# A change to a kernel

A Trainium2 kernel in raw Bass. Each change is traced through the code before it is run; then its result is given, and at the end why.

## The inputs

From the reference program:

~~~python
D_MODEL = 1024
BATCH = 1
SEQ = 512
DEPTH = 1
DEC_BATCH = 8
DEC_SEQ = 1
PAST_LEN = 4096
PAGE_SIZE = 128
CHUNK = 128
A_HEADS = 8
A_HEAD_DIM = D_MODEL // A_HEADS
A_WIDTH = A_HEADS * A_HEAD_DIM
B_HEAD_DIM = 64
B_HEADS = D_MODEL // B_HEAD_DIM
B_WIDTH = B_HEADS * B_HEAD_DIM
W_LORA = 64
A_LORA = 64
G_LORA = 128
SHIFT_WIDTH = 3 * B_WIDTH + W_LORA + A_LORA + G_LORA
OFF_U = 0
OFF_V = A_WIDTH
OFF_SHIFT = 2 * A_WIDTH
OFF_GATE_A = OFF_SHIFT + SHIFT_WIDTH
OFF_GATE_B = OFF_GATE_A + D_MODEL
IN_COLS = OFF_GATE_B + D_MODEL
N_GROUPS = 4
EXPERTS_PER_GROUP = 8
N_EXPERTS = N_GROUPS * EXPERTS_PER_GROUP
TOP_K = 2
D_EXPERT = 256
RMS_EPS = 1e-6
LN_EPS = 1e-5
GN_EPS = 64e-5
kernel_name = 'hybrid_sgu_rwkv7_hmoe_step'
~~~

The reference program's inputs, by name, type and shape:

~~~text
x_prompt: float32 [1, 512, 1024]
x_sample: float32 [8, 1, 1024]
state_wkv: float32 [1, 8, 16, 64, 64]
state_shift: float32 [1, 8, 3328]
norm_mix_w: float32 [1, 1024]
w_in: float32 [1, 1024, 7424]
sgu_ln_w: float32 [1, 8, 128]
sgu_ln_b: float32 [1, 8, 128]
sgu_w_s: float32 [1, 8, 128, 128]
sgu_b: float32 [1, 8, 128]
rwkv_mu: float32 [1, 3328]
w_lora_up: float32 [1, 64, 1024]
w_bias: float32 [1, 1024]
a_lora_up: float32 [1, 64, 1024]
a_bias: float32 [1, 1024]
g_lora_up: float32 [1, 128, 1024]
k_k: float32 [1, 1024]
k_a: float32 [1, 1024]
r_k: float32 [1, 16, 64]
lnx_w: float32 [1, 16, 64]
lnx_b: float32 [1, 16, 64]
proj_a: float32 [1, 1024, 1024]
proj_b: float32 [1, 1024, 1024]
w_out: float32 [1, 1024, 1024]
norm_ffn_w: float32 [1, 1024]
router_group: float32 [1, 1024, 4]
router_group_bias: float32 [1, 4]
router_expert: float32 [1, 1024, 32]
router_expert_bias: float32 [1, 32]
moe_w_gate: float32 [1, 32, 1024, 256]
moe_w_up: float32 [1, 32, 1024, 256]
moe_w_down: float32 [1, 32, 256, 1024]
norm_final_w: float32 [1024]
~~~

## The kernel

This version passes the check below. Parts that the changes do not touch are left out, as marked.

~~~python
import math
from collections import namedtuple
from contextlib import ExitStack
import concourse.bass as bass
from concourse import mybir
F32 = mybir.dt.float32
I32 = mybir.dt.int32
ALU = mybir.AluOpType
ACT = mybir.ActivationFunctionType
AX = mybir.AxisListType
P = 128
D = 1024
NK = D // P
TP = 512
TS = 8
T = TP + TS
TH = T // 2
NT = TP // P
HD = 64
# ... lines 20 to 31 left out
NE = 32
# ... lines 33 to 35 left out
CAP = P // 2
SLOTS = 7
SPARE = 26 % SLOTS
DOWNS = 8
SPARE_D = NE % DOWNS
EXTRA = 2 * T // CAP
# ... lines 42 to 54 left out
    def __init__(self, eng, sem, base=0):
        self.eng, self.sem, self.n, self.base = eng, sem, 0, base
    def did(self, ins):
        ins.then_inc(self.sem, 1)
        self.n += 1
# ... lines 60 to 70 left out
        step.did(eng.scalar_tensor_tensor(out=t, in0=t, scalar=-0.5, in1=x, op0=ALU.mult, op1=ALU.mult))
        step.wait()
        step.did(eng.scalar_tensor_tensor(out=y, in0=t, scalar=1.5, in1=y, op0=ALU.add, op1=ALU.mult))
# ... lines 74 to 79 left out
    start, rows = VEC[name]
# ... lines 81 to 95 left out
        step.did(eng.affine_select(out=view, in_=view, compare_op=op, fill=fill, base=base,
                                   pattern=pattern, channel_multiplier=cm))
# ... lines 98 to 111 left out
        rows = m.causal[HD * half:HD * (half + 1), :]
# ... lines 113 to 132 left out
    step.did(eng.scalar_tensor_tensor(out=out, in0=diff[:, :], scalar=mu, in1=cols[:, 1:T + 1],
                                      op0=ALU.mult, op1=ALU.add))
    step.wait()
def first_rows(eng, m, pair, own, sem):
    other = slice(HD, P) if own.start == 0 else slice(0, HD)
    which = own.start // HD
    first = m.cum[own, pair, 0:CH]
# ... lines 140 to 142 left out
    eng.tensor_tensor(m.L[own, pair, which, 0:CH], m.kk[own, pair, 0:CH], first, ALU.mult).then_inc(sem, 1)
# ... lines 144 to 175 left out
    def do(ins):
        step.did(ins)
        step.wait()
# ... lines 179 to 187 left out
def product(eng, bank, w, x, first=True, last=True):
    for k in range(NK // 2):
        ins = eng.matmul(bank[:, 0:TH], w[:, k, :], x[:, k, :], start=(first and k == 0), stop=(last and k == NK // 2 - 1),
                         skip_group_check=True)
# ... lines 192 to 208 left out
def phase_inputs(nc, m, a):
    ctx, sb, ps, sem = open_phase(nc)
    with ctx:
# ... lines 212 to 214 left out
        before = [sb(f"rk_before{e}", [P, T]) for e in range(2)]
# ... lines 216 to 227 left out
        rows = m.k_flat[:, 0:P]
# ... lines 229 to 340 left out
        def _(eng):
            def turn_x(at, j):
# ... lines 343 to 347 left out
                for h in range(2):
                    if at >= 2:
                        eng.wait_ge(s_xe, 2 * (at - 2) + h + 1)
                    for k in range(4):
                        kk = 4 * h + k
# ... lines 353 to 447 left out
        def _(eng):
# ... lines 449 to 463 left out
            for j in range(2, NT):
                eng.activation(x_tile[j], x_tile[j], ACT.Copy, scale=rstd[:, j:j + 1]).then_inc(s_scaled_late, 1)
            def turned(s):
                eng.wait_ge(s_prod, 7 * s + 1)
                if s >= 2:
                    eng.wait_ge(s_mixed, 2 * (s - 2) + 2)
                eng.activation(cols[s % 2][0][:, late], bank_x[:, 0:TH], ACT.Copy).then_inc(s_t1, 1)
            for n in range(2):
                eng.wait_ge(s_lp, n + 1)
                eng.activation(split(xcols[:, n, 1:T + 1]), halves(psl[n]), ACT.Copy).then_inc(s_le, 1)
# ... lines 474 to 476 left out
                if n == 0:
                    eng.activation(m.lora_in[0:HD, :], xs[0:HD, 0, :], ACT.Tanh).then_inc(s_lora, 1)
                    eng.activation(m.lora_in[HD:P, :], xs[HD:P, 0, :], ACT.Copy).then_inc(s_lora, 1)
# ... lines 480 to 492 left out
            def kept_sums(p):
                eng.wait_ge(s_bo, p + 1)
                eng.activation(split(ta[p % 2][:, :]), halves(psz), ACT.Copy).then_inc(s_bo_read, 1)
# ... lines 496 to 521 left out
            def shifted(s, e):
                c = at_row(s % 3, s // 3 * 2 + e)
                mu, src = vec(m, "rwkv_mu")[:, c:c + 1], cols[s % 2][e]
# ... lines 525 to 531 left out
                eng.activation(before[e][:, 1:TP], src[:, 1:TP], ACT.Copy, scale=mu).then_inc(s_before, 1)
            def first_block(s):
                eng.wait_ge(s_prod, 7 * s + 3)
                eng.activation(cols[s % 2][0][:, early], bank_x[:, 0:TH], ACT.Copy).then_inc(s_xf, 1)
# ... lines 536 to 571 left out
        def _(eng):
# ... lines 573 to 578 left out
            def columns(at, j):
                n = P if j < NT else TS
                for h in range(2):
                    eng.wait_ge(s_xt, 2 * at + h + 1)
                    w = vec(m, "norm_mix_w")[:, 4 * h:4 * h + 4].unsqueeze(2).to_broadcast([P, 4, n])
                    src = psx[2 * (at % 2) + h][:, 0:4 * n].rearrange("p (k t) -> p k t", t=n)
                    eng.tensor_tensor(m.xT[:, 4 * h:4 * h + 4, j * P:j * P + n], src, w, ALU.mult).then_inc(s_xe, 1)
# ... lines 586 to 767 left out
def phase_chunks(nc, m, a):
    ctx, sb, ps, sem = open_phase(nc)
    with ctx:
# ... lines 771 to 782 left out
        bank = [[m.psv[:, 0], m.psv[:, 1], ps("ck_b02", [P, 512]), ps("ck_b03", [P, 512])],
                [ps(f"ck_b1{n}", [P, 512]) for n in range(4)]]
# ... lines 785 to 801 left out
        def b64(ap, at=0):
# ... lines 803 to 972 left out
        def _(eng):
# ... lines 974 to 981 left out
            for n, t in ((0, m.r), (2, m.k), (3, m.v), (4, m.kk), (5, m.br)):
                eng.activation(V[:, n, :].rearrange("p (b n) -> p b n", b=TS), t[:, :, TP:T].rearrange("p n b -> p b n"),
                               ACT.Copy).then_inc(s_lw, 1)
# ... lines 985 to 990 left out
            for c in range(NC):
                for g in range(G):
                    eng.wait_ge(s_zt[g], c + 1)
                    eng.activation(Z[:, grp(g), :], b64(bank[g][0]), ACT.Copy).then_inc(s_z1[g], 1)
                for g in range(G):
                    if c:
                        eng.wait_ge(s_st[g], c)
                        eng.wait_ge(s_y[g], c)
                        eng.activation(wv[lo, grp(g), 0, :], st[lo, grp(g), :], ACT.Copy).then_inc(s_s0[g], 1)
                for g in range(G):
                    eng.wait_ge(s_tk[g], c + 1)
                    eng.activation(bkt[:, grp(g), :], b4(bank[g][2]), ACT.Copy).then_inc(s_bkt[g], 1)
                eng.wait_ge(s_tb[1], c + 1)
                eng.activation(wv[hi, grp(1), 0, :], b64(bank[1][3])[hi], ACT.Copy).then_inc(s_v_e[1], 1)
                eng.activation(wv[lo, grp(1), 1, :], b64(bank[1][3])[lo], ACT.Copy).then_inc(s_v_e[1], 1)
                for lv in range(NL):
                    if lv < NL - 1:
                        for g in range(G):
                            eng.wait_ge(s_z[g], c * (NL - 1) + lv + 1)
                            eng.activation(Z[:, grp(g), :], b64(bank[g][2]), ACT.Copy).then_inc(s_z_e[g], 1)
                    if lv == 2:
                        for g in range(G):
                            eng.wait_ge(s_rhs[g], c + 1)
                            eng.activation(rh[:, grp(g), :], b64(bank[g][0]), ACT.Copy).then_inc(s_rh_e[g], 1)
                    for g in range(G):
                        eng.wait_ge(s_x[g], c * NL + lv + 1)
                        eng.activation(X[:, grp(g), :], b64(bank[g][3]), ACT.Copy).then_inc(s_x_e[g], 1)
                    if lv == 0 and c + 1 < NC:
                        exponentials(c + 1)
                    if lv == 3:
                        for g in range(G):
                            eng.wait_ge(s_ry[g], c + 1)
                            eng.activation(m.r[:, grp(g), tokens(c)], b64(bank[g][0], GP * HD), ACT.Copy).then_inc(s_rh_e[g], 1)
                for g in range(G):
                    eng.wait_ge(s_u[g], c + 1)
                    eng.activation(wv[lo, grp(g), 0, :], b64(bank[g][2])[lo], ACT.Copy).then_inc(s_u_e[g], 1)
            for g in range(G):
                eng.wait_ge(s_fin, g + 1)
                eng.activation(sto[:, grp(g), :], b4(bank[g][2])[0:HD], ACT.Copy).then_inc(s_sto, 1)
        @block.vector
        def _(eng):
            step = Steps(eng, s_step)
            def masked_n(c, g):
                eng.wait_ge(s_eo[g], c + 1)
                eng.tensor_tensor(mbs[c % 2][:, grp(g), :], b4(bank[g][0]),
                                  m.causal[:, :].unsqueeze(1).to_broadcast([P, GP, P]), ALU.mult).then_inc(s_mb[g], 1)
# ... lines 1037 to 1043 left out
            def new_state(c, g):
# ... lines 1045 to 1049 left out
                eng.tensor_tensor(st[:, grp(g), :], st[:, grp(g), :],
                                  running(c, CH, CH + 1)[:, grp(g), :].to_broadcast([P, GP, HD]), ALU.mult).then_inc(s_st[g], 1)
# ... lines 1052 to 1096 left out
        def _(eng):
            def with_diagonal(c, g):
                eng.wait_ge(s_mb[g], c + 1)
                eng.tensor_tensor(nb[:, grp(g), :], mbs[c % 2][:, grp(g), 0:CH],
                                  m.ident2[:, :].unsqueeze(1).to_broadcast([P, GP, CH]), ALU.add).then_inc(s_nb[g], 1)
# ... lines 1102 to 1104 left out
                eng.tensor_tensor(X[:, grp(g), :], nb[:, grp(g), :],
                                  m.levels[:, 0, :].unsqueeze(1).to_broadcast([P, GP, CH]), ALU.mult).then_inc(s_x1[g], 1)
# ... lines 1107 to 1155 left out
def phase_gating(nc, m, a):
    ctx, sb, ps, sem = open_phase(nc)
    with ctx:
# ... lines 1159 to 1197 left out
        def _(eng):
            for t, src in ((lnw, a["sgu_ln_w"]), (lnb, a["sgu_ln_b"])):
                eng.dma_start(t[:, :], row(src)).then_inc(s_row, 16)
# ... lines 1201 to 1290 left out
        def _(eng):
# ... lines 1292 to 1297 left out
            for h in range(NP + 1):
# ... lines 1299 to 1302 left out
                eng.activation(tile_a(h)[:, late], bank_x[:, 0:TH], ACT.Copy).then_inc(s_t1, 1)
# ... lines 1304 to 1312 left out
        def _(eng):
            step = Steps(eng, s_step)
            def do(ins):
                step.did(ins)
                step.wait()
# ... lines 1318 to 1337 left out
            def turned(c):
                return pst[:, c * P:(c + 1) * P] if c < NT else psx[0:TS, 0:P]
            def rows(c):
                return P if c < NT else TS
# ... lines 1342 to 1427 left out
def load_set(eng, m, a, i):
    kind, pair = GATES_AHEAD[i]
    stage_b, proj = pair >= NP // 2, kind == "branch"
    src = (a["proj_b"] if stage_b else a["proj_a"]) if proj else a["w_in"]
    first = (0 if proj else OFF_GB if stage_b else OFF_GA) + pair % (NP // 2) * 2 * P
    eng.dma_start(m.w_set[:, i % SETS], w_cols(src, slice(first, first + 2 * P))).then_inc(m.s_set[i % SETS], 16)
def phase_merge(nc, m, a):
    ctx, sb, ps, sem = open_phase(nc)
    with ctx:
# ... lines 1437 to 1449 left out
        turned, means, squares = psq[:, 0:HD], psq[:, HD:2 * HD], psq[:, 2 * HD:3 * HD]
        by_pair = lambda ap: ap.rearrange("p (n b) -> p n b", b=TS)
        (s_t1, s_sum, s_xg, s_xp, s_g, s_mul, s_mg, s_ws, s_m, s_yc, s_sq, s_v, s_var, s_l, s_og, s_ogs, s_ln, s_rs,
         s_yb, s_step, s_rows) = \
            (sem("m_" + n) for n in ("t1", "sum", "xg", "xp", "g", "mul", "mg", "ws", "m", "yc", "sq", "v", "var", "l",
# ... lines 1455 to 1589 left out
        def _(eng):
# ... lines 1591 to 1601 left out
            for i in range(1, n_sets):
# ... lines 1603 to 1610 left out
                eng.activation(dst[:, 0, late], bank_x[:, 0:TH], ACT.Copy).then_inc(s_t1, 1)
# ... lines 1612 to 1618 left out
                if p < NP:
# ... lines 1620 to 1622 left out
                    eng.activation(split(og[:, p % 3, :]), halves(psl), ACT.Copy).then_inc(s_og, 1)
                    eng.wait_ge(s_og, p + 1)
                    eng.activation(ogs[:, p, :], og[:, p % 3, TP:T], ACT.Copy).then_inc(s_ogs, 1)
# ... lines 1626 to 1640 left out
            def do(ins):
                step.did(ins)
                step.wait()
# ... lines 1644 to 1813 left out
def load_gate_up(eng, m, a, x, expert):
    for half, sem in enumerate(m.s_gate_up[x]):
        rows = slice(half * NK // 2, (half + 1) * NK // 2)
        for n, src in enumerate((a["moe_w_gate"], a["moe_w_up"])):
            eng.dma_start(m.wgu[x][:, n, rows, :],
                          src[0, bass.ds(expert, 1)].rearrange("a (p k) f -> p (a k) f", p=P)[:, rows, :]).then_inc(sem, 16)
def load_down(eng, m, a, x, expert):
# ... lines 1821 to 1827 stand in the diff
    ctx, sb, ps, sem = open_phase(nc)
    NTT = NT + 1
    NL = NG + NE
    with ctx:
# ... lines 1832 to 1836 left out
        xn = sb("tl_xn", [P, NTT, D])
# ... lines 1838 to 1851 left out
        member = sb("ro_member", [P, NTT, NE])
# ... lines 1853 to 1864 left out
        gidx = sb("ex_gidx", [P, NE // 2 + 1], I32)
        xidx = sb("ex_xidx", [P, EXTRA + 1], I32)
        sidx = sb("ex_sidx", [P, NE + EXTRA], I32)
        gidx_now = sb("ex_gidx_now", [P, 1], I32)
        sidx_now = sb("ex_sidx_now", [P, 1], I32)
# ... lines 1870 to 1877 stand in the diff
        psB = m.psv
        psT = ps("tl_psT", [P, 2, 512])
        psC = ps("tl_psC", [P, 2, 512])
        psr, psl = psC[:, 0, :], psC[:, 1, :]
        pso = (psA, psB)
        psg = (psA[:, 0, :], psA[:, 1, :])
        psd = (psB[:, 0, :], psB[:, 1, :])
        psh = psr
        ranks_of = psl[:, 0:(NTT + 1) * NE].rearrange("p (t e) -> p t e", e=NE)
        totals = psl[:, NTT * NE:(NTT + 1) * NE]
        lists, lists_rs = psl[:, 256:256 + NE], psl[:, 256 + NE:256 + 2 * NE]
# ... lines 1889 to 1892 left out
        xg = xn[:, 2:4, :]
        xgT = xn[:, 0:2, :].rearrange("p a (k s) -> p a k s", s=P)
        yo = xn[:, 4, :].rearrange("p (x c) -> p x c", x=2)
        slots, trial, marks = (t[:, NK * T - 2 * NE:NK * T] for t in m.wide)
        trial, marks = (t.rearrange("p (t e) -> p t e", e=NE) for t in (trial, marks))
# ... lines 1898 to 1905 stand in the diff
        work = to_x.rearrange("p (c t e) -> p c t e", c=2, e=NE)
        at_list_x = to_x.rearrange("p (c t q) -> p c t q", c=2, q=2 * EXTRA)
        as_slot = lambda flat: flat.rearrange("p (n k f) -> p n k f", n=2, f=DE)
# ... lines 1909 to 1916 left out
        square_out = {0: xn[:, 1, :], NT: xn[:, 1, :], 1: xn[:, 2, :], 2: xn[:, 3, :], 3: xnT_all[:, 0:D]}
# ... lines 1918 to 1920 left out
        (s_w, s_o, s_os, s_lo, s_x2, s_sq, s_ms, s_xn, s_t1, s_t2, s_ts, s_te, s_te2, s_tes, s_r, s_lg, s_rts, s_zero,
         s_step) = (sem("o_" + n) for n in ("w", "o", "os", "lo", "x2", "sq", "ms", "xn", "t1", "t2", "ts", "te", "te2",
                                            "tes", "r", "lg", "rts", "zero", "step"))
        s_io, s_mb, s_rank, s_pick, s_slot, s_tot, s_listed, s_need, s_over, s_listed_x, s_d, s_e, s_exp, s_passes = \
            (sem("g_" + n) for n in ("io", "mb", "rank", "pick", "slot", "tot", "listed", "need", "over", "listed_x", "d",
# ... lines 1926 to 1928 left out
        (s_list, s_list_x, s_t, s_xgT, s_gu, s_sg, s_h, s_ht, s_hte, s_down, s_yo, s_now, s_gate, s_gu_free, s_d_free) = \
            (sem("e_" + n) for n in ("list", "list_x", "t", "xgT", "gu", "sg", "h", "ht", "hte", "d", "yo", "now", "gate",
# ... lines 1931 to 1936 left out
        at = {j: i for i, j in enumerate(order)}
        nth_of = {j: i + 1 for i, j in enumerate(order)}
        groups = ((0, NT), (1, 2), (3,))
        halves_of = (slice(0, CAP), slice(CAP, P))
# ... lines 1941 to 1948 left out
        def _(eng):
# ... lines 1950 to 1956 left out
            eng.wait_ge(s_t2, nth_of[1])
            for j in range(2):
                eng.wait_ge(s_keep[j], 16)
            eng.wait_ge(s_xn, nth_of[1])
# ... lines 1961 to 1971 left out
            eng.wait_ge(s_xn, NTT)
            load_down(eng, m, a, 5, 5)
            for k in range(SLOTS, NE):
                eng.wait_ge(s_gu, k - SLOTS + 1)
# ... lines 1976 to 1998 left out
            for i, j in enumerate(final):
# ... lines 2000 to 2006 left out
        def _(eng):
            eng.iota(pr[:, :], [[-1, NE]], base=NE, channel_multiplier=0, allow_small_or_imprecise_dtypes=True).then_inc(s_io, 1)
            eng.iota(nth[:, :], [[1, EXTRA]], base=0, channel_multiplier=0, allow_small_or_imprecise_dtypes=True).then_inc(s_io, 1)
            eng.iota(slots, [[1, CAP]], base=0, channel_multiplier=0, allow_small_or_imprecise_dtypes=True).then_inc(s_io, 1)
            for j, i in at.items():
# ... lines 2012 to 2017 stand in the diff
                eng.indirect_dma_start(out=xg[:, p % 2, :], out_offset=None, in_=m.d_tok,
                                       in_offset=bass.IndirectOffsetOnAxis(ap=gidx[:, p:p + 1], axis=0),
                                       bounds_check=T - 1, oob_is_err=False).then_inc(s_in[p % 2], 16)
            def scatter(x, rows):
                eng.indirect_dma_start(out=m.d_y2, out_offset=bass.IndirectOffsetOnAxis(ap=rows, axis=0),
                                       in_=yo[:, x, :], in_offset=None, bounds_check=4 * PITCH - 1, oob_is_err=False)\
                   .then_inc(s_y[x], 16)
            def scatter_block(k):
                eng.wait_ge(s_yo, k + 1)
                scatter(k % 2, sidx[:, k:k + 1])
            for j in range(NTT):
                eng.wait_ge(s_tok[j], 16)
            eng.wait_ge(s_list, 1)
            eng.wait_ge(s_t, 1)
            gather(1)
# ... lines 2033 to 2041 stand in the diff
                        eng.wait_ge(s_list_x, 1)
# ... lines 2043 to 2055 stand in the diff
                eng.sem_inc(s_gate, 1)
                scatter(0, sidx_now[:, 0:1])
            eng.wait_ge(s_in[0], n * 16 + NE // 4 * 16)
        @code.tensor
        def _(eng):
            def out_part(j, part):
                w = w_parts[part]
                for h in range(2):
                    for k in range(NK // 2):
                        last = eng.matmul(pso[j % 2][:, h, :], m.mg[:, part * NK // 2 + k, j * P:(j + 1) * P],
                                          w[:, k, h * 512:(h + 1) * 512],
                                          start=(part == 0 and k == 0), stop=(part == 1 and k == NK // 2 - 1),
                                          skip_group_check=(j == 0))
                last.then_inc((s_lo, s_o)[part], 1)
            def out_sample():
                for part, w in enumerate(w_parts):
                    for k in range(NK // 2):
                        for q in range(4):
                            last = eng.matmul(psl[32 * q:32 * q + TS, 0:256], m.mg[:, part * NK // 2 + k, TP:T],
                                              w[:, k, q * 256:(q + 1) * 256], start=(part == 0 and k == 0),
                                              stop=(part == 1 and k == NK // 2 - 1), tile_position=(0, 32 * q),
                                              skip_group_check=True)
                last.then_inc(s_os, 1)
            def turn_tile(j):
                eng.wait_ge(s_x2, nth_of[j])
# ... lines 2081 to 2090 left out
            def turn_sample():
                eng.wait_ge(s_x2, nth_of[NT])
# ... lines 2093 to 2105 left out
            def rank_tile(j):
                n, i = size[j], at[j]
                return eng.matmul(ranks_of[:, i, :], m.below[0:n, :], member[0:n, i, :], start=(i == 0), stop=False,
                                  skip_group_check=True)
            def count_tile(j):
                n, i = size[j], at[j]
                return eng.matmul(ranks_of[:, i + 1:NTT + 1, :], m.ones[0:n, :],
                                  member[0:n, i, :].unsqueeze(1).to_broadcast([n, NTT - i, NE]), start=False, stop=False,
                                  skip_group_check=True)
# ... lines 2115 to 2122 stand in the diff
                for c in range(2):
                    for rows in halves_of:
                        last = eng.matmul(psl[rows, 256:256 + 2 * NE], at_slot[0:n, at[j], c, :], at_list[0:n, at[j], c, :],
                                          start=False, stop=False, skip_group_check=True)
# ... lines 2127 to 2148 left out
            count_tile(0)
# ... lines 2150 to 2153 left out
            count_tile(NT)
            list_tile(0)
            list_tile(NT)
            eng.wait_ge(s_mb, 2)
            for j in (1, 2):
                rank_tile(j)
# ... lines 2160 to 2182 stand in the diff
                                         m.ident[:, :])
                last.then_inc(s_t, 1)
            def gate_up(x, at, slots_of, out, loaded):
                w = m.wgu[x].rearrange("p n k (h f) -> p k n h f", h=2)
                for kk in range(NK):
                    if kk % 4 == 0:
                        eng.wait_ge(m.s_gate_up[x][kk // 4], loaded)
                    for h, rows in enumerate(halves_of):
                        last = eng.matmul(psg[out][rows, 0:DE].rearrange("s (n f) -> s n f", n=2),
                                          xgT[:, at, kk, slots_of], w[:, kk, :, h, :], start=(kk == 0), stop=(kk == NK - 1))
                last.then_inc(s_gu, 1)
            def turn_h(out):
                eng.transpose(psh[:, 0:P], sg[:, out, :], m.ident[:, :]).then_inc(s_ht, 1)
            def down(x, out):
                for kk in range(DE // P):
                    for h, rows in enumerate(halves_of):
                        last = eng.matmul(psd[out][rows, :], hT[:, out, kk, :], m.wd[x][:, kk, h * 512:(h + 1) * 512],
                                          start=(kk == 0), stop=(kk == DE // P - 1))
                last.then_inc(s_down, 1)
            def turn_pair(p):
                eng.wait_ge(s_in[p % 2], 16 * (p // 2 + p % 2))
                if p > 1:
                    eng.wait_ge(s_xgT, 2 * p)
# ... lines 2206 to 2209 left out
                if k >= 2:
                    eng.wait_ge(s_yo, k - 1)
                down(k % DOWNS, k % 2)
# ... lines 2213 to 2222 stand in the diff
                    down_block(k - 1)
                eng.wait_ge(s_h, k + 1)
                if k:
# ... lines 2226 to 2229 left out
                if k == 4:
                    eng.wait_ge(s_over, 1)
                    for j in range(NTT):
                        for c in range(2):
                            for rows in halves_of:
                                last = eng.matmul(psl[rows, 320:320 + 2 * EXTRA], at_slot_x[0:size[j], c, at[j], :],
                                                  at_list_x[0:size[j], c, at[j], :],
                                                  start=False, stop=False, skip_group_check=True)
                    last.then_inc(s_listed_x, 1)
            down_block(NE - 1)
# ... lines 2240 to 2246 stand in the diff
                eng.wait_ge(s_hte, q + (NE + 1))
                eng.wait_ge(m.s_down[SPARE_D], q * 16 + (NE // DOWNS + 1) * 16)
                eng.wait_ge(s_yo, q + NE)
# ... lines 2250 to 2252 left out
            def kept(ps2, j):
                for h in range(2):
                    eng.matmul(ps2[:, h, :], m.ident[:, :], fx[:, j, h * 512:(h + 1) * 512], start=True, stop=False,
                               skip_group_check=True)
            def combined(ps2, j):
                eng.wait_ge(s_fy[j], 16)
                for c in range(2):
                    for h in range(2):
                        last = eng.matmul(ps2[:, h, :], diag[:, j // 2, c, :], fy[j // 2][:, j % 2, c, h * 512:(h + 1) * 512],
                                          start=False, stop=(c == 1), skip_group_check=True)
# ... lines 2263 to 2265 left out
            kept(psA, 0)
            eng.wait_ge(s_xgT, n * 2 + (NE + 2))
            kept(psT, 2)
            combined(psA, 0)
            combined(psT, 2)
        @code.scalar
        def _(eng):
# ... lines 2273 to 2278 left out
            def store(j):
                n, i = size[j], nth_of[j]
                eng.wait_ge(s_xn, i)
                eng.dma_start(m.d_tok[j * P:j * P + n, :], xn[0:n, j, :]).then_inc(s_tok[j], 16)
                eng.dma_start(m.d_x2[j * P:j * P + n, :], x2(j)).then_inc(s_keep[j], 16)
            def evacuate(j, half, s_from, s_to):
# ... lines 2285 to 2287 left out
                eng.activation(xnT[:, j % 2, 4 * half:4 * half + 4, :], psT[:, half, :].rearrange("p (k t) -> p k t", t=P),
                               ACT.Copy).then_inc(s_to, 1)
# ... lines 2290 to 2302 left out
            evacuate(2, 1, s_t2, s_te2)
            eng.wait_ge(s_r, 2)
            square(3)
# ... lines 2306 to 2316 stand in the diff
            eng.activation(top[:, 1, :], top[:, 1, :], ACT.Exp).then_inc(s_exp, 1)
            eng.activation(warm[:, :], ms[:, 0:1], ACT.Silu)
            def silu(out, scale):
                eng.activation(sg[:, out, :], psg[out][:, 0:P], ACT.Silu, scale=scale).then_inc(s_sg, 1)
            def hidden(out):
                eng.activation(hT[:, out, :, :], psh[:, 0:P].rearrange("p (k s) -> p k s", s=CAP), ACT.Copy).then_inc(s_hte, 1)
            eng.wait_ge(s_list, 2)
# ... lines 2324 to 2335 left out
            with eng.Fori(0, n) as q:
                eng.wait_ge(s_now, q * 2 + 1)
# ... lines 2338 to 2344 left out
            def square_final(i, src, r):
                eng.activation(junk[0:r, i % 2, :], src, ACT.Square, accum_out=fms[0:r, i:i + 1]).then_inc(s_fsq, 1)
# ... lines 2347 to 2362 left out
        def _(eng):
            step = Steps(eng, s_step)
            def do(ins):
                step.did(ins)
                step.wait()
# ... lines 2368 to 2389 left out
            def weighted(j):
                n = size[j]
                eng.wait_ge(s_x2, nth_of[j])
                eng.tensor_tensor(xn[0:n, j, :].rearrange("s (k p) -> s p k", p=P), x2(j).rearrange("s (p k) -> s p k", k=NK),
                                  gf[0:n, :].rearrange("s (p k) -> s p k", k=NK), ALU.mult).then_inc(s_xn, 1)
            def choose(group):
                first, count = at[group[0]], len(group)
                here = slice(first, first + count)
# ... lines 2398 to 2404 left out
                eng.wait_ge(s_lg, first + count)
                w32, b4, b32, most = trial[:, 0:count, :], q4[:, 0:count, :], marks[:, 0:count, :], mx[:, 0:count]
                def pick(src, best, order_of, scratch, width, out, op):
                    full = [P, count, width]
                    do(eng.tensor_reduce(best, src, AX.X, ALU.max))
                    if count == 1:
                        do(eng.scalar_tensor_tensor(out=scratch[:, 0, :], in0=src[:, 0, :], scalar=best, in1=order_of,
                                                    op0=ALU.is_ge, op1=ALU.mult))
                    else:
                        do(eng.tensor_tensor(scratch, src, best.unsqueeze(2).to_broadcast(full), ALU.is_ge))
                        do(eng.tensor_tensor(scratch, scratch, order_of.unsqueeze(1).to_broadcast(full), ALU.mult))
                    do(eng.tensor_reduce(most, scratch, AX.X, ALU.max))
                    do(eng.tensor_tensor(out, scratch, most.unsqueeze(2).to_broadcast(full), op))
# ... lines 2418 to 2424 left out
                pick(w32, top[:, 0, here], pr[:, :], b32, NE, oh[:, 0, here, :], ALU.is_equal)
                do(eng.scalar_tensor_tensor(out=w32, in0=oh[:, 0, here, :], scalar=-3e38, in1=w32, op0=ALU.mult, op1=ALU.add))
                pick(w32, top[:, 1, here], pr[:, :], b32, NE, oh[:, 1, here, :], ALU.is_equal)
                eng.tensor_tensor(member[:, here, :], oh[:, 0, here, :], oh[:, 1, here, :], ALU.add).then_inc(s_mb, 1)
                for c in range(2):
                    step.did(eng.tensor_tensor(at_list[:, here, c, 0:NE], oh[:, c, here, :],
                                               val[:, c, here].unsqueeze(2).to_broadcast([P, count, NE]), ALU.mult))
                for i in range(first, first + count):
                    step.did(eng.tensor_scalar(at_list[:, i, :, NE:2 * NE], oh[:, :, i, :], rstd[:, i:i + 1], None, ALU.mult))
            def place(first, last):
                count = last - first
                there = slice(first, last)
                for c in range(2):
                    step.did(eng.tensor_tensor(mine[:, 0:count, c, :], oh[:, c, there, :], ranks_of[:, there, :], ALU.mult))
                step.wait()
                do(eng.tensor_reduce(rk[:, :, there].rearrange("p c t -> p t c"), mine[:, 0:count, :, :], AX.X, ALU.add))
                full = [P, 2, CAP]
                for i in range(first, last):
                    last_one = eng.tensor_tensor(at_slot[:, i, :, :], slots.unsqueeze(1).to_broadcast(full),
                                                 rk[:, :, i].unsqueeze(2).to_broadcast(full), ALU.is_equal)
                    if i + 1 < last:
                        step.did(last_one)
                step.wait()
# ... lines 2448 to 2464 stand in the diff
            add(0)
            weighted(0)
            add(NT)
            weighted(NT)
            stats(0, 2)
            add(1)
            eng.wait_ge(s_ts, 1)
# ... lines 2472 to 2478 stand in the diff
            choose(groups[0])
            eng.wait_ge(s_sq, 3)
            weighted(2)
            stats(2, 4)
            eng.wait_ge(s_rank, 1)
# ... lines 2484 to 2494 stand in the diff
            pick(4, NTT)
# ... lines 2496 to 2507 stand in the diff
            for h, rows in enumerate(halves_of):
                step.did(eng.tensor_scalar(sidx[rows, 0:NE], lists[rows, :], 2.0, float(2 * EMPTY + h), ALU.mult, ALU.add))
            step.did(eng.tensor_copy(slot_rs[:, 0:NE], lists_rs))
            step.wait()
            eng.sem_inc(s_list, 1)
            eng.wait_ge(s_tot, 1)
            eng.tensor_scalar(need[:, :], totals, float(CAP - 1), None, ALU.add).then_inc(s_need, 1)
# ... lines 2515 to 2545 left out
            def overflow_lists():
# ... lines 2547 to 2550 left out
                do(eng.tensor_tensor(work, oh[:, :, :, :], late[:, :].unsqueeze(1).unsqueeze(1).to_broadcast([P, 2, NTT, NE]), ALU.mult))
                do(eng.tensor_reduce(lates[:, :, :], work, AX.X, ALU.add))
                do(eng.tensor_scalar(low[:, :, :], blk[:, :, :], 1.0, float(2 * EXTRA), ALU.is_lt, ALU.mult))
# ... lines 2554 to 2558 left out
                do(eng.tensor_tensor(flags, nth[:, :].unsqueeze(1).unsqueeze(1).to_broadcast(lists16),
                                     lates[:, :, :].unsqueeze(3).to_broadcast(lists16), ALU.is_equal))
                do(eng.tensor_tensor(at_list_x[:, :, :, 0:EXTRA], flags, val[:, :, :].unsqueeze(3).to_broadcast(lists16), ALU.mult))
                for c in range(2):
                    do(eng.tensor_tensor(flags[:, c], flags[:, c], rstd[:, :].unsqueeze(2).to_broadcast([P, NTT, EXTRA]), ALU.mult))
                slots64 = [P, 2, NTT, CAP]
                do(eng.tensor_tensor(at_slot_x, slots.unsqueeze(1).unsqueeze(1).to_broadcast(slots64),
                                     spot[:, :, :].unsqueeze(3).to_broadcast(slots64), ALU.is_equal))
                eng.sem_inc(s_over, 1)
            def extra_indices():
                eng.wait_ge(s_listed_x, 1)
                step.did(eng.tensor_copy(slot_rs[:, NE:NE + EXTRA], lists_x_rs))
                step.did(eng.tensor_scalar(xidx[:, 0:EXTRA], lists_x, float(EMPTY), None, ALU.add))
                for h, rows in enumerate(halves_of):
                    step.did(eng.tensor_scalar(sidx[rows, NE:NE + EXTRA], lists_x[rows, :], 2.0, float(2 * EMPTY + h),
# ... lines 2574 to 2580 stand in the diff
                    for c in range(2):
                        step.did(eng.tensor_scalar(diag[:, d, c, :], m.ident[:, :], m.weight[:, c, at[j]:at[j] + 1], None, ALU.mult))
                step.wait()
                eng.sem_inc(s_diag, 1)
            weights()
            for k in range(NE):
                eng.wait_ge(s_sg, k + 1)
                product(k % 2, slot_rs[:, k:k + 1])
                if turned_at(k):
                    eng.wait_ge(s_t, turned_at(k) + 1)
                    turned(turned_at(k) % 2)
# ... lines 2592 to 2600 left out
                    n = passes(eng)
                if k == NE - 2:
                    diagonals()
# ... lines 2604 to 2610 stand in the diff
                eng.wait_ge(s_down, q + (NE + 1))
                eng.wait_ge(s_y[0], q * 16 + NE // 2 * 16)
                eng.tensor_copy(sidx_now[:, :], sidx[:, bass.ds(q + NE, 1)]).then_inc(s_now, 1)
# ... lines 2614 to 2616 left out
                turned(0)
# ... lines 2618 to 2628 left out
            def scaled(i, src, dst, gain):
                n = size[final[i]]
                eng.scalar_tensor_tensor(out=dst, in0=src, scalar=rstd[0:n, i:i + 1], in1=gain, op0=ALU.mult, op1=ALU.mult)\
# ... lines 2632 to 2659 left out
def build(nc, a):
# ... lines 2661 to 2663 left out
    m.d_tok = nc.dram_tensor("d_tok", (T, D), F32, kind="Internal").ap()
# ... lines 2665 to 2669 left out
    whole, sb = scope()
    with whole:
# ... lines 2672 to 2682 left out
        m.s_gate_up = [[whole.enter_context(nc.semaphore(f"s_gate_up{x}{half}")) for half in range(2)] for x in range(SLOTS)]
# ... lines 2684 to 2694 left out
        mixer, sb = scope()
        with mixer:
# ... lines 2697 to 2744 left out
            m.psA = across.enter_context(nc.psum_tensor("tl_psA", [P, 2, 512], F32))
            phase_merge(nc, m, a)
        late, sb = scope()
# ... lines 2748 to 2770 left out
~~~

## The check

Each version is built for the chip and then run in the instruction-level simulator with its race detector on. The run must end, and the outputs must be finite and agree with the reference within bounds. A version can fail by a data race, a semaphore race, a deadlock, NaN or inf, wrong values, a read of memory that it has not written, or a refusal by the build. The simulator fills memory that was never written with NaN and refuses most reads of bytes that still belong to an earlier tile.

## Change 1, to the kernel above

~~~diff
--- before.py
+++ after.py
@@ -1821,7 +1821,7 @@
     eng.dma_start(m.wd[x][:, :, :], a["moe_w_down"][0, bass.ds(expert, 1)].rearrange("a (k p) c -> p (a k) c", p=P))\
        .then_inc(m.s_down[x], 16)
 def turned_at(k):
-    return NE // 2 if k == NE - 2 else k // 2 + 1 if k % 2 and k < NE - 1 else 0
+    return 0 if k % 2 else k // 2 + 1
 EMPTY = 1 << 14
 PITCH = 1 << 10
 def phase_tail(nc, m, a):
@@ -1870,8 +1870,8 @@
         sg = sb("ex_sg", [P, 2, P])
         hT = sb("ex_hT", [P, 2, DE // P, CAP])
         lists_in = sb("ro_lists_in", [P, 4 * NTT * NE])
-        picked = sb("ro_picked", [P, 2, P])
-        want = sb("ro_want", [P, NTT, 2])
+        picked = sb("ro_picked", [P, NTT, CAP])
+        want = sb("ro_want", [P, NTT])
         warm = sb("ex_warm", [P, 1])
         fms = sb("fi_ms", [P, NTT])
         psA = m.psA
@@ -1898,8 +1898,6 @@
         mine = sg[:, :, :].rearrange("p n s -> p (n s)")[:, 0:6 * NE].rearrange("p (t c e) -> p t c e", c=2, e=NE)
         to_slot, to_x = x2s[:, 0:2 * NTT * CAP], x2s[:, 2 * NTT * CAP:2 * NTT * (CAP + NE)]
         at_slot = to_slot.rearrange("p (t c s) -> p t c s", c=2, s=CAP)
-        early_picked = hT[:, :, :, :].rearrange("p x k s -> p x (k s)")
-        picks = (early_picked[:, 0, :], early_picked[:, 1, :], picked[:, 0, :], picked[:, 1, :], early_picked[:, 0, :])
         at_list = lists_in[:, :].rearrange("p (t c e) -> p t c e", c=2, e=2 * NE)
         past = to_slot[:, 0:EXTRA * NE].rearrange("p (q e) -> p q e", e=NE)
         at_slot_x = to_slot.rearrange("p (c t s) -> p c t s", c=2, s=CAP)
@@ -2012,6 +2010,7 @@
                 eng.iota(val[:, :, i], [[PITCH, 2]], base=j * P - EMPTY, channel_multiplier=1,
                          allow_small_or_imprecise_dtypes=True).then_inc(s_io, 1)
             eng.memset(xidx[:, :], EMPTY).then_inc(s_io, 1)
+            eng.memset(gidx_now[:, :], EMPTY).then_inc(s_io, 1)
             for t in (oh, rk, top, logits, member, pg):
                 eng.memset(t[tuple([slice(None)] * len(t.shape))], 0.0).then_inc(s_io, 1)
             def gather(p):
@@ -2033,9 +2032,8 @@
             gather(2)
             eng.wait_ge(s_list, 2)
             for p in range(1, NE // 2 + 1):
-                if p > 1:
-                    scatter_block(2 * p - 4)
-                    scatter_block(2 * p - 3)
+                for k in range(max(0, 2 * p - 5), 2 * p - 3):
+                    scatter_block(k)
                 if p + 2 <= NE // 2:
                     eng.wait_ge(s_t, p + 1)
                     if p + 2 == NE // 2:
@@ -2043,13 +2041,13 @@
                     gather(p + 2)
                 if p == NE // 4:
                     n = passes(eng)
-            scatter_block(NE - 2)
-            scatter_block(NE - 1)
+            for k in range(NE - 3, NE):
+                scatter_block(k)
             with eng.Fori(0, n) as q:
                 eng.wait_ge(s_now, q * 2 + 1)
                 eng.sem_inc(s_gate, 1)
-                eng.indirect_dma_start(out=xg[0:CAP, 0, :], out_offset=None, in_=m.d_tok,
-                                       in_offset=bass.IndirectOffsetOnAxis(ap=gidx_now[0:CAP, 0:1], axis=0),
+                eng.indirect_dma_start(out=xg[:, 0, :], out_offset=None, in_=m.d_tok,
+                                       in_offset=bass.IndirectOffsetOnAxis(ap=gidx_now[:, 0:1], axis=0),
                                        bounds_check=T - 1, oob_is_err=False).then_inc(s_in[0], 16)
                 eng.wait_ge(s_now, q * 2 + 2)
                 eng.wait_ge(s_yo, q + (NE + 1))
@@ -2115,8 +2113,8 @@
             def first_rows_of(j):
                 n = size[j]
                 for kk in range(NK):
-                    last = eng.matmul(psA[:, kk // 4, (kk % 4) * P:(kk % 4 + 1) * P], xn[0:n, j, kk * P:(kk + 1) * P],
-                                      picks[at[j]][0:n, :], start=(j == 0 and kk % 4 == 0), stop=(j == 3), skip_group_check=True)
+                    last = eng.matmul(psA[:, kk // 4, (kk % 4) * CAP:(kk % 4 + 1) * CAP], xn[0:n, j, kk * P:(kk + 1) * P],
+                                      picked[0:n, at[j], :], start=(j == 0 and kk % 4 == 0), stop=(j == 3), skip_group_check=True)
                 return last
             def list_tile(j):
                 n = size[j]
@@ -2160,23 +2158,24 @@
                 last = count_tile(j)
             last.then_inc(s_rank, 1)
             turn_tile(3)
+            eng.wait_ge(s_xn, nth_of[2])
+            eng.wait_ge(s_pick, 1)
+            first_rows_of(0)
             eng.wait_ge(s_lg, 4)
             scores(3).then_inc(s_r, 1)
-            eng.wait_ge(s_xn, NTT)
+            first_rows_of(NT)
             eng.wait_ge(s_pick, 2)
-            for j in (0, NT, 1):
+            for j in (1, 2):
                 first_rows_of(j)
             eng.wait_ge(s_mb, 3)
             rank_tile(3).then_inc(s_rank, 1)
-            first_rows_of(2)
+            eng.wait_ge(s_xn, NTT)
             eng.wait_ge(s_pick, 3)
             first_rows_of(3).then_inc(s_t, 1)
             eng.wait_ge(s_slot, 2)
             for j in (1, 2, 3):
                 last = list_tile(j)
             last.then_inc(s_listed, 1)
-            eng.wait_ge(s_list, 2)
-            count_tile(3).then_inc(s_tot, 1)
             def turn(at):
                 for kk in range(NK):
                     last = eng.transpose(psT[:, kk // 4, (kk % 4) * P:(kk % 4 + 1) * P], xg[:, at, kk * P:(kk + 1) * P],
@@ -2213,10 +2212,13 @@
             eng.wait_ge(s_te, NT)
             eng.wait_ge(s_te2, NT)
             for k in range(NE):
-                eng.wait_ge(s_xgT, 2 * (k // 2) + 2)
+                eng.wait_ge(s_xgT, 2 * ((k + 1) // 2) + 2)
                 if k >= 2:
                     eng.wait_ge(s_h, k - 1)
-                gate_up(k % SLOTS, k // 2 % 2, halves_of[k % 2], k % 2, 32 * (k // SLOTS + 1))
+                gate_up(k % SLOTS, (k + 1) // 2 % 2, halves_of[(k + 1) % 2 if k else 0], k % 2, 32 * (k // SLOTS + 1))
+                if k == 0:
+                    eng.wait_ge(s_list, 2)
+                    count_tile(3).then_inc(s_tot, 1)
                 if turned_at(k):
                     turn_pair(turned_at(k))
                 if k:
@@ -2240,7 +2242,7 @@
             with eng.Fori(0, n) as q:
                 eng.wait_ge(s_xgT, q * 2 + (NE + 2))
                 eng.wait_ge(s_h, q + NE)
-                gate_up(SPARE, 0, halves_of[0], 0, q * 32 + 160)
+                gate_up(SPARE, 0, halves_of[1], 0, q * 32 + 160)
                 eng.wait_ge(s_h, q + (NE + 1))
                 eng.wait_ge(s_hte, q + NE)
                 turn_h(0)
@@ -2306,11 +2308,11 @@
             evacuate(3, 0, s_t1, s_te)
             evacuate(3, 1, s_t2, s_te2)
             store(3)
-            def rows(at, src=psT):
-                eng.activation(xgT[:, at, 0:4, :], src[:, 0, :].rearrange("p (k s) -> p k s", s=P), ACT.Copy).then_inc(s_xgT, 1)
+            def rows(at):
+                eng.activation(xgT[:, at, 0:4, :], psT[:, 0, :].rearrange("p (k s) -> p k s", s=P), ACT.Copy).then_inc(s_xgT, 1)
             eng.wait_ge(s_t, 1)
             eng.wait_ge(s_tok[0], 16)
-            rows(0, psA)
+            eng.activation(xgT[:, 0, 0:4, 0:CAP], psA[:, 0, 0:4 * CAP].rearrange("p (k s) -> p k s", s=CAP), ACT.Copy).then_inc(s_xgT, 1)
             eng.wait_ge(s_d, 1)
             eng.activation(gx[:, :, :], gx[:, :, :], ACT.Exp).then_inc(s_exp, 1)
             eng.wait_ge(s_e, 1)
@@ -2448,17 +2450,14 @@
                 last_one.then_inc(s_slot, 1)
             def pick(first, last):
                 here = slice(first, last)
-                do(eng.scalar_tensor_tensor(out=want[:, here, :], in0=ranks_of[:, here, 0:2], scalar=1.0, in1=member[:, here, 0:2],
+                full = [P, last - first, CAP]
+                do(eng.scalar_tensor_tensor(out=want[:, here], in0=ranks_of[:, here, 0], scalar=1.0, in1=member[:, here, 0],
                                             op0=ALU.add, op1=ALU.mult))
-                for i in range(first, last, 2):
-                    count = min(2, last - i)
-                    full = [P, 2 * count, CAP]
-                    out = (picked if i == 2 else early_picked)[:, 0:count, :].rearrange("p i (e s) -> p (i e) s", e=2)
-                    ranks = want[:, i:i + count, :].rearrange("p i e -> p (i e)").unsqueeze(2).to_broadcast(full)
-                    eng.scalar_tensor_tensor(out=out, in0=slots.unsqueeze(1).to_broadcast(full), scalar=1.0, in1=ranks,
-                                             op0=ALU.add, op1=ALU.is_equal).then_inc(s_pick, 1)
-            def turned(at, src=psT):
-                eng.tensor_copy(xgT[:, at, 4:8, :], src[:, 1, :].rearrange("p (k s) -> p k s", s=P)).then_inc(s_xgT, 1)
+                eng.scalar_tensor_tensor(out=picked[:, here, :], in0=slots.unsqueeze(1).to_broadcast(full), scalar=1.0,
+                                         in1=want[:, here].unsqueeze(2).to_broadcast(full), op0=ALU.add, op1=ALU.is_equal)\
+                   .then_inc(s_pick, 1)
+            def turned(at):
+                eng.tensor_copy(xgT[:, at, 4:8, :], psT[:, 1, :].rearrange("p (k s) -> p k s", s=P)).then_inc(s_xgT, 1)
             eng.wait_ge(m.s_rt, 80)
             eng.tensor_tensor(m.rt[:, :, :], m.rt[:, :, :], vec(m, "norm_ffn_w").unsqueeze(2).to_broadcast([P, NK, NL]),
                               ALU.mult).then_inc(s_rts, 1)
@@ -2472,7 +2471,7 @@
             eng.tensor_copy(xnTs[:, :, :], turned_s).then_inc(s_tes, 1)
             weighted(1)
             add(2)
-            eng.wait_ge(s_io, 15)
+            eng.wait_ge(s_io, 16)
             eng.wait_ge(s_keep[NT], 16)
             eng.wait_ge(s_tok[NT], 16)
             eng.wait_ge(s_r, 1)
@@ -2484,11 +2483,12 @@
             place(0, 2)
             eng.wait_ge(s_r, 2)
             choose(groups[1])
+            pick(0, 2)
             add(3)
             weighted(3)
             stats(4, NTT)
             eng.wait_ge(s_rank, 2)
-            pick(0, 4)
+            pick(2, 4)
             eng.wait_ge(s_r, 3)
             choose(groups[2])
             eng.wait_ge(s_rank, 3)
@@ -2496,12 +2496,12 @@
             place(2, NTT)
             eng.wait_ge(s_t, 1)
             eng.wait_ge(s_tok[0], 16)
-            turned(0, psA)
+            eng.tensor_copy(xgT[:, 0, 4:8, 0:CAP], psA[:, 1, 0:4 * CAP].rearrange("p (k s) -> p k s", s=CAP)).then_inc(s_xgT, 1)
             eng.wait_ge(s_listed, 1)
-            for h, rows in enumerate(halves_of):
-                step.did(eng.tensor_scalar(gidx[rows, 0:NE // 2], lists[rows, h::2], float(EMPTY), None, ALU.add))
+            step.did(eng.tensor_scalar(gidx[0:CAP, 1:NE // 2 + 1], lists[0:CAP, 1::2], float(EMPTY), None, ALU.add))
+            step.did(eng.tensor_scalar(gidx[CAP:P, 1:NE // 2], lists[CAP:P, 2::2], float(EMPTY), None, ALU.add))
             step.wait()
-            eng.tensor_scalar(gidx[:, 0:NE // 2], gidx[:, 0:NE // 2], -1 - PITCH, None, ALU.bitwise_and).then_inc(s_list, 1)
+            eng.tensor_scalar(gidx[:, 1:NE // 2], gidx[:, 1:NE // 2], -1 - PITCH, None, ALU.bitwise_and).then_inc(s_list, 1)
             eng.tensor_tensor(gx[:, :, :], logits[:, :, 0:NG], pg[:, :].unsqueeze(2).to_broadcast([P, NTT, NG]), ALU.subtract)\
                .then_inc(s_d, 1)
             eng.tensor_tensor(top[:, 1, :], top[:, 1, :], top[:, 0, :], ALU.subtract).then_inc(s_e, 1)
@@ -2574,7 +2574,9 @@
                                                ALU.mult, ALU.add))
                 step.wait()
                 do(eng.tensor_scalar(xidx[:, 0:EXTRA], xidx[:, 0:EXTRA], -1 - PITCH, None, ALU.bitwise_and))
-                eng.tensor_copy(gidx[:, NE // 2:NE // 2 + 1], xidx[:, 0:1]).then_inc(s_list_x, 1)
+                last_pair = gidx[0:CAP, NE // 2:NE // 2 + 1]
+                do(eng.tensor_scalar(last_pair, last_pair, -1 - PITCH, None, ALU.bitwise_and))
+                eng.tensor_copy(gidx[CAP:P, NE // 2:NE // 2 + 1], xidx[CAP:P, 0:1]).then_inc(s_list_x, 1)
             def diagonals():
                 eng.wait_ge(s_gu, NE - 4)
                 for d, j in enumerate((0, 2)):
@@ -2604,7 +2606,7 @@
             result_block(NE - 1)
             with eng.Fori(0, n) as q:
                 eng.tensor_copy(rs_now[:, :], slot_rs[:, bass.ds(q + NE, 1)])
-                eng.tensor_copy(gidx_now[0:CAP, :], xidx[0:CAP, bass.ds(q + 1, 1)]).then_inc(s_now, 1)
+                eng.tensor_copy(gidx_now[CAP:P, :], xidx[CAP:P, bass.ds(q + 1, 1)]).then_inc(s_now, 1)
                 eng.wait_ge(s_now, q * 2 + 1)
                 eng.wait_ge(s_sg, q + (NE + 1))
                 product(0, rs_now[:, 0:1])
~~~

### Trace

1. Hunks in order.
 - `turned_at`: even k now gives k//2+1, odd k gives 0.
 - `picked` is now [P, NTT, CAP] and `want` is [P, NTT]. `early_picked` and `picks` are removed.
 - GpSimd: a memset of `gidx_now` is added, the scatters shift by one, and the spare gather covers all 128 rows.
 - TensorE: `first_rows_of` writes 64-column pieces of `psA` and starts earlier. `count_tile(3)` moves behind `gate_up` 0. The pair and half indices shift, and the spare pass takes `halves_of[1]`.
 - ScalarE and VectorE: half-width copies of the first rows; `pick(0, 2)` and `pick(2, 4)` replace `pick(0, 4)`; s_io is waited to 16; new `gidx` columns, `last_pair` and `gidx_now[CAP:P]`.

2. Do blocks and rows match? `gate_up` uses pair (k+1)//2 and half (k+1)%2.
 - k=0: pair 0, half 0. k=1: pair 1, half 0. k=2: pair 1, half 1. k=15: pair 8, half 0. k=31: pair 16, half 0.
 - `lists[0:CAP, 1::2]` gives 16 columns for `gidx` 1..16, so pair p holds expert 2p-1.
 - `lists[CAP:P, 2::2]` gives 15 columns, so pair p holds expert 2p.
 - Pair 16's upper half comes from `xidx[CAP:P, 0:1]`, and its lower half is masked through `last_pair`. `gidx` has 17 columns.
 The mapping is consistent.

3. Turn counts. Turns 1..16 fall at k=0,2,..,30.
 - `gate_up` at k=1 waits for s_xgT 4 (pairs 0 and 1), and at k=31 for 34. The spare loop also begins at 34, which is 17 pairs times 2.
 - `turn_pair(16)` waits for s_in[0] at 16*8=128, and the gathers 2,4,..,16 are eight.
 - Is `xgT` overwritten while in use? Pair 2 reuses `xgT[:, 0]` at k=2. The turn follows `gate_up` 2 in TensorE order, and block 0 was its only reader. That closes through s_t.

4. Gathers and scatters. `gather(p + 2)` waits for s_t at p+1, so turn p has read `xg[:, p % 2]`. Scatters: p=1 none, p=2 block 0, p=3 blocks 1 and 2, p=16 blocks 27 and 28, then 29..31. Each block is sent once.

5. The spare gather. Rows 0:64 of `gidx_now` hold EMPTY=16384, above T-1=519, with `oob_is_err=False`, so those rows keep older finite data in `xg`. Is the memset ordered before the DMA reads it? s_io counts 3 iotas, 5 `val` iotas, the `xidx` and `gidx_now` memsets and 6 more: 16. VectorE's `eng.wait_ge(s_io, 16)` precedes its s_now increment, on which GpSimd waits. The first extra block is pair 16's half 1, and later ones land in rows 64:128, matching `halves_of[1]`.

6. First rows. Each `psA` bank receives four pieces of 64 columns, 0..255. `start` is set only for j==0 and kk%4==0, and `first_rows_of(0)` is still issued first in each bank. Per the Trainium skill's PSUM page, the later matmuls without the flag overwrite where bits are clear and add where they are set, so the order 0, NT, 1, 2, 3 sums properly. Was tile 2's result read out of `psA`? `add(2)` precedes `pick(0, 2)` on VectorE, and `turn_tile` waits for s_x2. Both half-width copies come after s_t 1, and `gate_up` 0 reuses `psA` only at s_xgT 2.

7. `count_tile(3)` after `gate_up` 0: it waits for s_list 2, so VectorE has finished with `lists`. VectorE waits for s_tot before its block loop, while `gate_up` 0 needs only weights and s_xgT 2. No cycle appears. `picked` grows by 256 bytes and `want` shrinks by 20; the total cannot be formed.

8. s_pick: three increments, from (0,2), (2,4) and (4,5). TensorE waits for 1 before tiles 0 and NT, 2 before tiles 1 and 2, and 3 before tile 3. Does TensorE reach `turn_tile(3)` without a cycle? That needs `add(3)`, which follows `pick(0, 2)`; that pick has no wait on s_pick or on later TensorE work. No deadlock.

9. What does the new `pick(0, 2)` read, and who else is in that bank? Its first line reads `in0=ranks_of[:, here, 0]`, and `ranks_of` is `psl[:, 0:(NTT + 1) * NE]`, in the single bank `psC[:, 1, :]`. On VectorE the order is: s_rank 1, `place(0, 2)`, s_r 2, `choose(groups[1])`, `pick(0, 2)`, and only after `add(3)` the wait `eng.wait_ge(s_rank, 2)`.

10. TensorE at that time: `eng.wait_ge(s_mb, 2)`, then for j in (1, 2) `rank_tile(j)` and `last = count_tile(j)`, then `last.then_inc(s_rank, 1)`. The second s_mb increment sits on the `member` write inside `choose(groups[1])`, ahead of its `at_list` operations and of `pick(0, 2)`. So TensorE is released to write `ranks_of[:, 2, :]` to `ranks_of[:, 5, :]` in `psl` while VectorE goes on to read `ranks_of[:, 0:2, 0]` in `psl`.

11. Could something order them? For the writes to come first, VectorE would need s_rank 2 before the read; that wait comes later. For the read to come first, TensorE would need a pick semaphore before `rank_tile(1)`; its first s_pick wait follows `turn_tile(3)`. Lines 2154 to 2160 are all printed between listing and diff, so no wait hides in that loop. The `step` waits inside `do` involve VectorE alone.

12. Do disjoint columns save it? Bytes do not overlap: slots 0 and 1 are read, slots 2 to 5 are written. But the Trainium skill's PSUM page says a TensorE write and a VectorE read in one bank and quadrant at once collide even at disjoint columns, and asks for semaphores per bank. Both operands span all four quadrants. In the old code, s_rank 2 came before `pick(0, 4)`, and the next write to `psl`, `rank_tile(3)`, waited for s_mb 3, issued after the pick. The change removes that separation for tiles 0 and NT.

13. `pick(2, 4)` stands behind s_rank 2, and s_mb 3 follows it, so it is safe. `pick(4, NTT)` keeps its place behind s_rank 3.

14. Weighing: indices, counts, gather bounds and accumulation flags hold. The one fault is the unordered pair in bank `psl`: `pick(0, 2)` reading against `rank_tile`/`count_tile` of tiles 1 and 2. The missing order is present on every schedule, though actual overlap in time depends on how long four small matmuls take beside the four `at_list` operations. The values themselves would be right, so the forecast is a report of a PSUM bank conflict by the race detector. The remaining doubt is whether it judges by bank or by bytes and time.

Verdict before the run: it fails with a data race (chance of passing: 27 in 100).

### Result

The version failed with a data race.

~~~text
PsumBankConflict: PSUM bank conflict (core 0): DVE READ(tl_psC) and the earlier PE WRITE(tl_psC) both use PSUM bank 7, partitions 0-31, and nothing orders them: the earlier instruction is PE instruction #4499 and engine DVE is only synchronized with PE instructions through #4490.
Prior Instruction I-10355 :  PE Matmult wait:S[g_slot]>=1 out=[dt.float32@tl_psC_set+576:[[1024, 128], [1, 128]]] in=[dt.float32@ro_member_set+32:[[160, 8], [0, 4], [1, 32]], dt.float32@ones_set:[[128, 8], [1, 128]]] start_tensor_calc=False stop_tensor_calc=False tile_size=(32, 128) tile_position=(0, 0) 
Current Instruction I-12136 : DVE TensorScalarPtr out=[dt.float32@ro_want_set:[[5, 128], [1, 2]]] in=[dt.float32@tl_psC_set+512:[[1024, 128], [32, 2]], 1, dt.float32@ro_member_set:[[160, 128], [32, 2]]] op0=AluOpType.add reverse0=False op1=AluOpType.mult reverse1=False apply_transpose=False is_tensor_scalar_addr=False is_scalar_tensor_tensor=True is_tensor_tensor_scan=False negate_second_output=False  update:S[o_step]++1
~~~

## Trying a fix

Steps 9 to 12 name the right read, but the message names an earlier writer. The DVE read at tl_psC+512 with stride 32 and count 2 is pick(0, 2). PE #4499 writes from +576, repeats ro_member+32 four times and waits for g_slot>=1: it is count_tile(NT). place(0, 2) raises s_slot to 1, which frees count_tile(NT), list_tile(0) and list_tile(NT) to write psl, bank 7. Change 1 puts pick(0, 2) after that increment and before the s_rank 2 wait. DVE therefore knows PE only through #4490. A repair must finish the read after s_rank 1 and before s_slot 1. Moving it merely ahead of choose(groups[1]) would cover s_mb 2 but not these writes. Directly before place(0, 2) covers both; pick(4, NTT) already precedes place(2, NTT).

~~~diff
--- before.py
+++ after.py
@@ -2481,8 +2481,8 @@
             stats(2, 4)
             eng.wait_ge(s_rank, 1)
+            pick(0, 2)
             place(0, 2)
             eng.wait_ge(s_r, 2)
             choose(groups[1])
-            pick(0, 2)
             add(3)
             weighted(3)
~~~

The read now finishes inside do before place(0, 2) can raise s_slot, so the PE writes released by s_slot 1 or s_mb 2 come after it. Its ranks are the ones place reads, and member is ordered through s_mb 1 and s_rank 1. The s_pick counts stay 1, 2, 3, and no new wait can form a cycle. The remaining risk is a fault later in the block loop or the spare passes, which this early stop hid. Chance of passing: 84 in 100.

The patched version passed the check.

The run confirms that with `pick(0, 2)` ahead of `place(0, 2)` no conflict is reported and nothing hidden behind it fails; the patched version was not run on a chip. The patch cures the fault and keeps the change. It gives up the pick's place behind `place(0, 2)` and `choose(groups[1])`: s_slot 1, and the writes behind it, now also wait for the pick's read. The forecast's "ordered through s_mb 1 and s_rank 1" rests on left-out lines. Its "A repair must finish the read after s_rank 1 and before s_slot 1" is too strict: a read between s_rank 2 and s_mb 3, as before the change, is ordered too, but it gives up the earlier pick.

## Why change 1 failed

The deciding rule, from the Trainium skill's PSUM page and the message alike, is that two engines' accesses to one PSUM bank and quadrant need an order, even at disjoint columns.

Before the change the `psl` reads of `pick(0, 4)` stood between s_rank 2 and s_mb 3. The writes that s_slot 1 releases precede s_rank 2 in TensorE's order, and the next write waited for s_mb 3. On a chip, overlap would raise `PSUM_COLLISION` and can corrupt the read; whether the two overlap in time there was not tested.

The trace in hindsight. Steps 9 and 12 decided it: the moved read of `psl` and the rule per bank. Step 14 is false in "The one fault is the unordered pair" of "tiles 1 and 2": the reported writer is `count_tile(NT)`, released by s_slot 1. Step 14 is also false for a chip in "The values themselves would be right": a read that collides can return wrong data. Step 11 is too narrow in "TensorE would need a pick semaphore before `rank_tile(1)`": the patch adds no such wait, since a read that finishes before the s_mb 2 increment is ordered by it. An order only before `rank_tile(1)` would also leave `count_tile(NT)`, which precedes it, unordered. The s_slot wait is in left-out lines and only the message shows it; the tile 1 and 2 pair was printed and is unordered too. The counts recomputed hold: s_io 16, s_xgT 34, s_in[0] 128, scatters 0 to 31, `picked` plus 256 bytes. The result settles step 14's doubt: the detector judges by bank, partitions (0-31 in the message) and order, not by bytes. The patched version passed with those counts untouched.

To carry over. When a PSUM access is moved past a semaphore increment on its own engine, list every access by another engine to the same bank and quadrant which the increment releases, disjoint columns included, starting with the first instruction behind that wait, and check that something else still orders each one against the moved access.
